# A change to a kernel

A Trainium2 kernel in raw Bass. Each change is traced through the code before it is run; then its result is given, and at the end why.

## The inputs

From the reference program:

~~~python
D_MODEL = 1024
BATCH = 1
SEQ = 256
DEPTH = 1
C_CONV = D_MODEL
K_CONV = 31
HEAD_DIM = 64
N_HEADS = D_MODEL // HEAD_DIM
N_KV_HEADS = N_HEADS // 8
GROUP = N_HEADS // N_KV_HEADS
WINDOW = 128
Q_BLOCK = 128
N_EXPERTS = 32
TOP_K = 4
D_FF = D_MODEL
SWIGLU_LIMIT = 7.0
SWIGLU_ALPHA = 1.702
MOE_BLOCK = 128
EPS = 1e-5
N_GLU = 2 * C_CONV
N_Q = N_HEADS * HEAD_DIM
N_KV = N_KV_HEADS * HEAD_DIM
N_GATE = 2 * D_MODEL
N_IN = N_GLU + N_Q + 2 * N_KV + N_GATE
kernel_name = "hybrid_conformer_swa_sink_alibi_moe"
_drawn_inputs = setup_inputs
def setup_inputs(seed: int = 0) -> dict:
    key = jax.random.key(seed)
    ks = jax.random.split(key, 26)
    f = jnp.float32
    nrm = lambda k, shape, s: jax.random.normal(k, shape, f) * s
    D, F, E = D_MODEL, D_FF, N_EXPERTS
    return {
        "x": nrm(ks[0], (BATCH, SEQ, D), 1.0),
        "g_mix": 1.0 + nrm(ks[1], (D,), 0.05),
        "w_in": nrm(ks[2], (D, N_IN), D ** -0.5),
        "b_in": nrm(ks[3], (N_IN,), 0.02),
        "conv_w": nrm(ks[4], (K_CONV, C_CONV), K_CONV ** -0.5),
        "conv_b": nrm(ks[5], (C_CONV,), 0.02),
        "conv_ln_g": 1.0 + nrm(ks[6], (C_CONV,), 0.05),
        "conv_ln_b": nrm(ks[7], (C_CONV,), 0.02),
        "w_conv_out": nrm(ks[8], (C_CONV, D), C_CONV ** -0.5),
        "b_conv_out": nrm(ks[9], (D,), 0.02),
        "attn_sinks": nrm(ks[10], (N_HEADS,), 0.5),
        "w_attn_out": nrm(ks[11], (N_Q, D), N_Q ** -0.5),
        "b_attn_out": nrm(ks[12], (D,), 0.02),
        "w_out": nrm(ks[13], (D, D), D ** -0.5),
        "g_ffn": 1.0 + nrm(ks[14], (D,), 0.05),
        "w_router": nrm(ks[15], (D, E), D ** -0.5),
        "b_router": nrm(ks[16], (E,), 0.01),
        "w_gate": nrm(ks[17], (E, D, F), D ** -0.5),
        "b_gate": nrm(ks[18], (E, F), 0.02),
        "w_up": nrm(ks[19], (E, D, F), D ** -0.5),
        "b_up": nrm(ks[20], (E, F), 0.02),
        "w_down": nrm(ks[21], (E, F, D), F ** -0.5),
        "b_down": nrm(ks[22], (E, D), 0.02),
        "g_final": 1.0 + nrm(ks[23], (D,), 0.05),
    }
def setup_inputs(seed=0):
    import zlib
    import numpy as np
    out = dict(_drawn_inputs(seed))
    spreads = {}
    factors = {'conv_ln_b': 3.074, 'b_gate': 6.501, 'b_up': 8.0, 'b_down': 6.139}
    for name, (base, spread) in spreads.items():
        noise = np.random.default_rng([zlib.crc32(name.encode()), seed]).standard_normal(out[name].shape)
        drawn = base * np.exp(spread * noise) if base else spread * noise
        out[name] = __import__('jax').numpy.asarray(drawn.astype(out[name].dtype))
    for name, factor in factors.items():
        out[name] = (out[name] * factor).astype(out[name].dtype)
    return out
~~~

## The kernel

This version passes the check below. Parts that the changes do not touch are left out, as marked.

~~~python
import concourse.bass as bass
from concourse import mybir
from contextlib import ExitStack
P = 128
D = 1024
T = 256
TT = T // P
C = D // P
KTAPS = 31
HD = 64
NH = 16
GROUP = 8
NE = 32
TOPK = 4
CAP = 64
# ... lines 16 to 18 left out
SCALE = HD ** -0.5
SLOPES = [2.0 ** (-8.0 * (h + 1) / NH) for h in range(NH)]
# ... lines 21 to 25 left out
PIECE = 2048
COLS = PIECE // C
KPP = PIECE // D
N_GLU, N_Q, N_KV = 2 * D, D, 2 * 2 * HD
GLU_COLS = [off + COLS * i for i in range(D // COLS) for off in (0, D)]
IN_COLS = GLU_COLS + [N_GLU + COLS * i for i in range((N_Q + N_KV + 2 * D) // COLS)]
NZ = len(IN_COLS)
N_GLUP = len(GLU_COLS)
N_QP = N_Q // COLS
KV_PIECE = N_GLUP + N_QP
GATE0 = KV_PIECE + 1
NO = D // COLS
NW = D // (P * KPP)
CONV0 = NZ
ATTN0 = NZ + NO
WOUT0 = NZ + 2 * NO
FRONT = WOUT0 + NW
# ... lines 43 to 46 left out
VEC = {}
# ... lines 48 to 50 left out
    VEC[_name] = (_row, _n // P)
    _row += _n // P
VROWS = _row
def build(nc, t_in, out):
# ... lines 55 to 57 left out
    X = mybir.AxisListType.X
    ctx = ExitStack()
    with ctx:
        def sb(name, shape, dt=f32):
            return ctx.enter_context(nc.sbuf_tensor(name, shape, dt))
        def sem(name):
            return ctx.enter_context(nc.semaphore(name))
        ring = sb("ring", [P, SLOTS, PIECE])
        x = sb("x_tok", [P, TT, D])
        xh = sb("x_normed", [P, TT, D])
        hT = sb("hT", [P, C, T])
        u = sb("u_padded", [P, C, KTAPS - 1 + T])
        cv = sb("conv_out", [P, C, T])
        gates = sb("gates", [P, 2 * C, T])
        qT = sb("qT", [P, C, T])
        kdup = sb("kT_both_halves", [P, 2, T])
# ... lines 74 to 77 left out
        pt = attn[:, 6 * 4 * P:].rearrange("p (k s) -> p k s", k=3)
# ... lines 79 to 81 left out
        vecs = sb("vectors", [P, VROWS])
# ... lines 83 to 85 left out
        ident = sb("ident", [P, P])
        ones = sb("ones", [P, P])
        ones_h = sb("ones_bf16", [P, P], bf16)
        before = sb("strictly_before", [P, P], bf16)
        ndist = sb("minus_distance", [P, 2 * P])
        iota = sb("slot_iota", [P, 2, CAP])
        sinks = sb("sinks", [P, NH])
        brt = sb("b_router", [P, NE])
        wrt = sb("w_router", [P, C, NE])
        eps = sb("eps", [P, 1])
        ss = sb("sums_of_squares", [P, 3, TT])
        std = sb("stds", [P, 2, TT])
        rstd = sb("rstds", [P, 2, TT])
# ... lines 99 to 102 left out
        sinks8 = sb("sinks_over_scale", [P, NH])
# ... lines 104 to 124 left out
                ap = ap.rearrange("p (a b) -> p a b", a=dims[0])
            if len(dims) == 3:
                ap = ap.rearrange("p (a b c) -> p a b c", a=dims[0], b=dims[1])
            return ap
# ... lines 129 to 135 stand in the diff
        wT = vT[0:NE, :]
        more = [spare[:], over(hT, 0, PIECE), over(u, 0, PIECE), attn[:, 0:PIECE], attn[:, PIECE:2 * PIECE],
                over(qT, 0, PIECE)]
        gmin, sig, uclip, hidden = (over(gates, 512 * k, 512) for k in range(4))
        actT, xg, xT, yb = over(gates, 2048, 4, 2, CAP), over(gates, 2560, 512), over(gates, 3072, 4, 2, CAP), over(gates, 3584, 512)
        bdown = over(cv, 0, D)
        sel = over(cv, 1024, TT, CAP)
        selw = over(cv, 1152, TT, 2 * CAP)
        swT = over(cv, 1408, TT, P)
        bsel = over(cv, 1664, CAP)
        bgate, bup = rows_d[0:NE, :], rows_d[NE:2 * NE, :]
        gfin = glu_work
        ysum = xh
        tab = over(gates, 0, EXTRA, (PASSES - 1) * NE)
        tab2 = over(gates, 1536, EXTRA, (PASSES - 1) * NE)
        rel = over(kdup, 0, PASSES - 1, NE)
        pos, blockno, eids, zero96, enum = (over(kdup, 96, 96), over(kdup, 192, EXTRA), over(kdup, 208, EXTRA),
                                            over(kdup, 224, 96), over(kdup, 320, NE))
# ... lines 154 to 159 stand in the diff
        further_full = [sem(f"further_full{i}") for i in range(MPE)]
        slot_full = [sem(f"slot_full{i}") for i in range(SLOTS)]
        piece_done = sem("piece_done")
        consts = sem("consts")
        u_zero, u_ready = sem("u_zero"), sem("u_ready")
        squares, squares_dve, stds = sem("squares"), sem("squares_dve"), sem("stds")
        z_out, gates_on = sem("z_out"), sem("gates_on")
        ln_sq, ln_std, ln_sig = sem("ln_sq"), sem("ln_std"), sem("ln_sig")
        exps, pt_out, ot_out = sem("exps"), sem("pt_out"), sem("ot_out")
        vecsT, cwT, xTp = sem("vecsT"), sem("cwT"), sem("xTp")
        vtr, s_done, pt_done, pv_done, ln_mean, ln_var = (sem("vtr"), sem("s_done"), sem("pt_done"), sem("pv_done"),
                                                          sem("ln_mean"), sem("ln_var"))
        hfT_done, logit_done, rank_done = sem("hfT_done"), sem("logit_done"), sem("rank_done")
        dve = sem("dve_step")
# ... lines 174 to 184 stand in the diff
        gmin_ready, sig_ready, act_steps, act_ready = sem("gmin_ready"), sem("sig_ready"), sem("act_steps"), sem("act_ready")
        actT_done, actT_out, yb_out = sem("actT_done"), sem("actT_out"), sem("yb_out")
        y_done, ysum_ready = sem("y_done"), sem("ysum_ready")
        def vec(name, c, rows=slice(0, P)):
            return vecs[rows, VEC[name][0] + c:VEC[name][0] + c + 1]
        def by_cols(n):
            return ring[:, n % SLOTS, :].rearrange("p (c n) -> p c n", c=C)
        def by_rows(n):
            return ring[:, n % SLOTS, :].rearrange("p (k n) -> p k n", k=KPP)
        def arrived(eng, n, later=0):
            eng.wait_ge(slot_full[n % SLOTS], 16 * (n // SLOTS + 1) + 16 * later)
        def moe_slot(m):
            s = m % MSLOTS
            if s < SLOTS:
                return by_rows(FRONT + s)
            return more[s - SLOTS].rearrange("p (k n) -> p k n", k=KPP)
# ... lines 201 to 210 left out
        def _(sp):
            sp.dma_start(x[:], t_in["x"].rearrange("a (t p) d -> p (a t) d", p=P)).then_inc(x_loaded, 16)
            sp.wait_ge(vecs_loaded, 16 * (len(VEC) + 1))
            def fetch(n, dst, src):
                if n >= SLOTS:
                    sp.wait_ge(piece_done, n - SLOTS + 1)
                sp.dma_start(dst, src).then_inc(slot_full[n % SLOTS], 16)
# ... lines 218 to 248 left out
            def expert_pieces(b, r, cycle):
                for j in range(MPE):
                    if isinstance(b, int) and b * MPE + j < MSLOTS:
                        continue
                    sp.wait_ge(piece_done, b * MPE + (FRONT + j - MSLOTS + 1))
# ... lines 254 to 257 left out
            with sp.If(NE < n_blocks):
                sp.wait_ge(ov_ready, 1)
                sp.wait_ge(piece_done, FRONT + NE * MPE)
                with sp.Fori(NE, NBLK) as b:
                    with sp.If(b < n_blocks):
                        e = sp.value_load(eid_i[0:1, bass.ds(b - NE, 1)], min_val=0, max_val=NE - 1)
                        for j in range(MPE):
                            sp.wait_ge(piece_done, b * MPE + (FRONT + j - MPE + 1))
# ... lines 266 to 271 left out
        def _(pool):
            own = [0]
            def step(ins):
                own[0] += 1
                ins.then_inc(consts, 1)
                pool.wait_ge(consts, own[0])
# ... lines 278 to 282 left out
            pool.memset(u[:, :, 0:KTAPS - 1], 0.0).then_inc(u_zero, 1)
            pool.dma_start(sinks[:], t_in["attn_sinks"].partition_broadcast(P)).then_inc(small_loaded, 16)
            pool.dma_start(brt[:], t_in["b_router"].partition_broadcast(P)).then_inc(small_loaded, 16)
# ... lines 286 to 305 left out
            for rows in (slice(0, NE), slice(NE, 2 * NE)):
                step(pool.affine_select(out=ehot[rows, 0:NE], in_=ehot[rows, 0:NE], compare_op=ALU.not_equal, fill=1.0,
                                        base=0, pattern=[[-1, NE]], channel_multiplier=1))
            pool.wait_ge(u_zero, 1)
            for i in range(N_GLUP // 2):
                pool.wait_ge(z_out, 2 * i + 2)
                pool.tensor_tensor(u[:, 2 * i:2 * i + 2, KTAPS - 1:], u[:, 2 * i:2 * i + 2, KTAPS - 1:],
                                   sigb[:, i % 2], ALU.mult).then_inc(u_ready, 1)
            pool.wait_ge(cwT, 1)
            pool.dma_start(bgate, t_in["b_gate"]).then_inc(bgu_loaded, 16)
            pool.dma_start(bup, t_in["b_up"]).then_inc(bgu_loaded, 16)
        @block.scalar
        def _(act):
# ... lines 319 to 333 stand in the diff
                for j in range(2):
                    last = act.activation(dst[j], bank[n % 3][:, j * T:(j + 1) * T], func,
                                          bias=vec("b_in", IN_COLS[n] // P + j))
                return last.then_inc(z_out, 1)
            for i in range(N_GLUP // 2):
                evacuate(2 * i, [u[:, 2 * i + j, KTAPS - 1:] for j in range(2)])
                if i >= 2:
                    act.wait_ge(u_ready, i - 1)
                act.wait_ge(piece_done, 2 * i + 2)
                for j in range(2):
                    last = act.activation(sigb[:, i % 2, j, :], bank[(2 * i + 1) % 3][:, j * T:(j + 1) * T], ACT.Sigmoid,
                                          bias=vec("b_in", IN_COLS[2 * i + 1] // P + j))
                last.then_inc(z_out, 1)
            for i in range(N_QP):
                evacuate(N_GLUP + i, [qT[:, 2 * i + j, :] for j in range(2)])
            act.wait_ge(piece_done, KV_PIECE + 1)
            for g in range(2):
                rows = slice(g * HD, (g + 1) * HD)
                act.activation(kdup[rows, g, :], bank[KV_PIECE % 3][rows, 0:T], ACT.Identity,
                               bias=vec("b_in", IN_COLS[KV_PIECE] // P, rows))
            act.activation(vT[:], bank[KV_PIECE % 3][:, T:2 * T], ACT.Identity,
                           bias=vec("b_in", IN_COLS[KV_PIECE] // P + 1)).then_inc(z_out, 1)
            act.wait_ge(z_out, KV_PIECE + 1)
            for g in range(2):
                act.dma_start(kdup[(1 - g) * HD:(2 - g) * HD, g, :], kdup[g * HD:(g + 1) * HD, g, :]).then_inc(k_swapped, 16)
            def gate_piece(i):
                evacuate(GATE0 + i, [gates[:, 2 * i + j, :] for j in range(2)])
            def transposed_probs(q):
                if q >= 1:
# ... lines 363 to 375 stand in the diff
                for j in range(4):
                    for n, (lo, hi) in enumerate(((0, P), (P, 3 * P))):
                        act.activation(sc[:, q % 2, j, lo:hi], sc[:, q % 2, j, lo:hi], ACT.Exp, scale=SCALE,
                                       bias=sneg[:, q % 2, n, j:j + 1], accum_out=ssum[:, q % 2, n, j:j + 1])
                act.activation(ssnk[:, q % 2], ssnk[:, q % 2], ACT.Exp).then_inc(exps, 1)
            for i in range(4):
                gate_piece(i)
            exponentials(0)
# ... lines 384 to 407 stand in the diff
            act.dma_start(bdown[0:NE, :], t_in["b_down"]).then_inc(bdown_loaded, 16)
            act.dma_start(gfin, t_in["g_final"].partition_broadcast(P)).then_inc(gfin_loaded, 16)
            def copy_xg(k):
                act.wait_ge(gathered, k + 1)
                act.activation(xg, G[:], ACT.Copy).then_inc(xg_out, 1)
            def moe_block(b, off):
                act.wait_ge(gmin_ready, b + 1)
                act.activation(sig, gmin, ACT.Sigmoid, scale=ALPHA).then_inc(sig_ready, 1)
                copy_xg(b + (off + 1))
                act.wait_ge(actT_done, b + 1)
                act.activation(actT, A[:].rearrange("p (k h s) -> p k h s", k=4, h=2), ACT.Copy).then_inc(actT_out, 1)
                act.wait_ge(swT_done, b + 2)
                act.activation(swT, B[:, 0:T].rearrange("p (t s) -> p t s", t=TT), ACT.Copy).then_inc(swT_out, 1)
                act.wait_ge(piece_done, b * MPE + (FRONT + 3 * NW))
                act.activation(yb, DN[:], ACT.Copy).then_inc(yb_out, 1)
# ... lines 423 to 425 left out
            act.wait_ge(n_ready, 1)
            n_blocks = act.value_load(nblk_i[0:1, 0:1], min_val=NE, max_val=NBLK)
            with act.If(NE < n_blocks):
                copy_xg(NE + 1)
# ... lines 430 to 436 stand in the diff
            def step(ins):
# ... lines 438 to 448 stand in the diff
            dv.wait_ge(stds, 1)
            step(dv.reciprocal(rstd[:, 0, :], std[:, 0, :]))
            for t in range(TT):
                dv.tensor_scalar(xh[:, t, :], x[:, t, :], rstd[:, 0, t:t + 1], None, ALU.mult).then_inc(xh_ready, 1)
            g0 = VEC["g_mix"][0]
            for i in range(4):
                dv.wait_ge(xTp, i + 1)
                dv.tensor_tensor(hT[:, 2 * i:2 * i + 2, :], bank[i][:].rearrange("p (c t) -> p c t", c=2),
                                 vecs[:, g0 + 2 * i:g0 + 2 * i + 2].unsqueeze(2).to_broadcast([P, 2, T]),
                                 ALU.mult).then_inc(hT_ready, 1)
            cb = VEC["conv_b"][0]
            dv.wait_ge(cwT, 1)
            dv.tensor_copy(cw[:], bank[7][:, 0:C * KTAPS].rearrange("p (c k) -> p c k", c=C)).then_inc(cw_out, 1)
            dv.wait_ge(small_loaded, 48)
            step(dv.tensor_scalar(sinks8[:], sinks[:], 1.0 / SCALE, None, ALU.mult))
            dv.wait_ge(cw_out, 1)
            with dv.Fori(0, C // 2) as i:
                dv.wait_ge(u_ready, i + 1)
                for k in range(KTAPS):
                    for j in range(2):
                        src = u[:, bass.ds(2 * i + j, 1), k:k + T].rearrange("p a t -> p (a t)")
                        dst = cv[:, bass.ds(2 * i + j, 1), :].rearrange("p a t -> p (a t)")
                        w = cw[:, bass.ds(2 * i + j, 1), k:k + 1].rearrange("p a t -> p (a t)")
                        if k == 0:
                            ins = dv.tensor_scalar(dst, src, w, vecs[:, bass.ds(cb + 2 * i + j, 1)], ALU.mult, ALU.add)
                        else:
                            dv.wait_ge(taps, 2 * KTAPS * i + 2 * k + j - 1)
                            ins = dv.scalar_tensor_tensor(dst, src, w, dst, ALU.mult, ALU.add)
# ... lines 477 to 491 stand in the diff
                                                   bank[4 + j // 2][:, (j % 2) * T:(j % 2 + 1) * T], ALU.mult, ALU.add)
# ... lines 493 to 502 stand in the diff
                step(dv.tensor_tensor(ssum[:, q % 2], ssum[:, q % 2], ssnk[:, q % 2], ALU.add))
                step(dv.reciprocal(ssum[:, q % 2], ssum[:, q % 2]))
                for n, (lo, hi) in enumerate(((0, P), (P, 3 * P))):
                    last = dv.tensor_tensor(sc[:, q % 2, :, lo:hi], sc[:, q % 2, :, lo:hi],
                                            ssum[:, q % 2, n, :].unsqueeze(2).to_broadcast([P, 4, hi - lo]), ALU.mult)
                last.then_inc(p_ready, 1)
            def out_piece(k, i):
                n = (CONV0, ATTN0)[k] + i
                dv.wait_ge(piece_done, n + 1)
                dv.wait_ge(gates_on, 1)
                for j in range(2):
                    c = 2 * i + j
                    last = dv.scalar_tensor_tensor(gates[:, k * C + c, :], bank[n % 3][:, j * T:(j + 1) * T],
                                                   vec(("b_conv_out", "b_attn_out")[k], c), gates[:, k * C + c, :],
                                                   ALU.add, ALU.mult)
                last.then_inc(y_out, 1)
            def further_blocks():
                NP = PASSES - 1
                own = [0]
                def step(ins):
                    own[0] += 1
                    ins.then_inc(ov_step, 1)
                    dv.wait_ge(ov_step, own[0])
# ... lines 526 to 537 left out
                def picked(dst, values):
                    step(dv.tensor_tensor(tab2, tab, values.unsqueeze(1).to_broadcast([P, EXTRA, NP * NE]), ALU.mult))
                    step(dv.reduce_sum(dst, tab2, axis=X))
                relf = rel.rearrange("p a b -> p (a b)")
                for t in range(TT):
                    for k in range(NP):
                        last = dv.tensor_scalar(rel[:, k, :], rank[:, t, 0:NE], -float(CAP * (k + 1)), None, ALU.add)
# ... lines 545 to 552 left out
                step(last)
                picked(eids, relf)
                step(dv.tensor_scalar(ehot[:, NE:NBLK], eids[0:2 * NE, :], epart[:, 0:1], None, ALU.is_equal))
                dv.tensor_copy(eid_i[:], eids).then_inc(ov_ready, 1)
# ... lines 557 to 567 stand in the diff
            for c in range(C):
                last = dv.tensor_scalar(cen[:, c, :], cen[:, c, :], vec("conv_ln_g", c), vec("conv_ln_b", c), ALU.mult, ALU.add)
            last.then_inc(ln_z, 1)
            divide(1)
            dv.wait_ge(ln_sig, 1)
            dv.tensor_tensor(cen[:], cen[:], sq, ALU.mult).then_inc(silu_ready, 1)
            mask_and_max(2)
            divide(2)
            mask_and_max(3)
            out_piece(0, 0)
            divide(3)
            for i in range(1, NO):
                out_piece(0, i)
            for i in range(NO):
                out_piece(1, i)
# ... lines 583 to 610 stand in the diff
            fourth = m8[:, :, TOPK - 1:TOPK].to_broadcast([P, TT, NE])
            dv.tensor_tensor(eq, L, fourth, ALU.is_equal)
            step(dv.tensor_tensor(gt, L, fourth, ALU.is_gt))
            for t in range(TT):
                step(dv.tensor_tensor_scan(cum[:, t, :], eq[:, t, :], eq[:, t, :], 0.0, ALU.add, ALU.max))
            step(dv.reduce_sum(quota[:, 0, :], gt, axis=X))
            step(dv.tensor_tensor(cum, cum, quota[:, 0, :].unsqueeze(2).to_broadcast([P, TT, NE]), ALU.add))
            step(dv.scalar_tensor_tensor(tmp, cum, float(TOPK), eq, ALU.is_le, ALU.mult))
            step(dv.tensor_tensor(member[:], gt, tmp, ALU.add))
            dv.tensor_copy(member_h[:], member[:]).then_inc(member_ready, 1)
            dv.wait_ge(le_exp, 1)
            step(dv.tensor_tensor(le, le, member[:], ALU.mult))
            step(dv.reduce_sum(quota[:, 1, :], le, axis=X))
            step(dv.reciprocal(quota[:, 2, :], quota[:, 1, :]))
            dv.wait_ge(consts, 18)
            step(dv.tensor_tensor(wts[:, :, 0:NE], le, quota[:, 2, :].unsqueeze(2).to_broadcast([P, TT, NE]), ALU.mult))
# ... lines 627 to 637 left out
            def tokensT(b, k):
# ... lines 639 to 641 left out
                dv.tensor_tensor(xT, G[:].rearrange("p (k h s) -> p k h s", k=4, h=2), ge, ALU.mult).then_inc(xT_ready, 1)
            def moe_block(b, off):
# ... lines 644 to 649 left out
                dv.wait_ge(piece_done, b * MPE + (FRONT + NW))
                dv.tensor_scalar(gmin, A[:], LIMIT, None, ALU.min).then_inc(gmin_ready, 1)
                dv.wait_ge(sig_ready, b + 1)
                dv.tensor_tensor(gmin, gmin, sig, ALU.mult).then_inc(act_steps, 1)
                dv.wait_ge(piece_done, b * MPE + (FRONT + 2 * NW))
                dv.tensor_scalar(uclip, B[:], LIMIT, -LIMIT, ALU.min, ALU.max).then_inc(act_steps, 1)
                dv.wait_ge(act_steps, 2 * b + 2)
                dv.scalar_tensor_tensor(hidden, uclip, 1.0, gmin, ALU.add, ALU.mult).then_inc(act_ready, 1)
# ... lines 658 to 663 left out
            step(dv.reduce_sum(nblk_f[:, 0:1], flag[:].rearrange("p a b -> p (a b)"), axis=X))
            dv.tensor_scalar(nblk_i[:], nblk_f[:, 0:1], float(NE), None, ALU.add).then_inc(n_ready, 1)
            tokensT(0, 0)
            dv.wait_ge(swT_done, 1)
            dv.tensor_copy(wT, bank[5][0:NE, 0:T]).then_inc(wT_out, 1)
# ... lines 669 to 676 left out
                    with dv.If(b < n_blocks):
                        moe_block(b, 1)
            for t in range(TT):
                dv.wait_ge(y_done, t + 1)
# ... lines 681 to 693 stand in the diff
            pe.wait_ge(consts, 2)
            pe.wait_ge(vecs_loaded, 16 * (len(VEC) + 1))
            pe.transpose(bank[6][:, 0:VROWS], vrows[:], ident[0:VROWS, 0:VROWS]).then_inc(vecsT, 1)
            for c in range(C):
                last = pe.transpose(bank[7][:, c * KTAPS:(c + 1) * KTAPS], cwrows[:, c * P:(c + 1) * P],
                                    ident[0:KTAPS, 0:KTAPS])
            last.then_inc(cwT, 1)
            def transpose_x(banks, done):
                for i in range(4):
                    for j in range(2):
                        for t in range(TT):
                            c = 2 * i + j
                            last = pe.transpose(bank[banks[i]][:, j * T + t * P:j * T + (t + 1) * P],
                                                xh[:, t, c * P:(c + 1) * P], ident[:])
                    last.then_inc(done, 1)
            pe.wait_ge(xh_ready, TT)
            transpose_x((0, 1, 2, 3), xTp)
            pe.wait_ge(hT_ready, 4)
            def project(n, src):
                arrived(pe, n)
                if n >= 3:
                    m = n - 3
                    if m < NZ:
                        pe.wait_ge(z_out, m + 1)
                    else:
                        pe.wait_ge(y_out, m - NZ + 1)
                w = by_cols(n)
                for j in range(2):
                    for c in range(C):
# ... lines 723 to 819 stand in the diff
            pe.matmul(bank[4][:, NE:2 * NE], before[:], member_h[:, 1, :], start=False, stop=True)
            pe.matmul(bank[4][:, 2 * NE:3 * NE], ones_h[:], member_h[:, 0, :], start=True, stop=False)
            pe.matmul(bank[4][:, 2 * NE:3 * NE], ones_h[:], member_h[:, 1, :], start=False, stop=True).then_inc(rank_done, 1)
            def gather(k):
                pe.wait_ge(sel_ready, k + 1)
                for t in range(TT):
                    for h in range(2):
                        last = pe.matmul(G[h * CAP:(h + 1) * CAP, :], sel[:, t, :], xh[:, t, h * 512:(h + 1) * 512],
                                         start=(t == 0), stop=(t == TT - 1))
                last.then_inc(gathered, 1)
            def tokensT(k):
                pe.wait_ge(xg_out, k + 1)
                for i in range(4):
                    last = pe.transpose(G[:, i * P:(i + 1) * P], xg[:, i * P:(i + 1) * P], ident[:])
                last.then_inc(xT_done, 1)
            def scatter(ends=False):
                for t in range(TT):
                    for h in range(2):
                        rows = slice(h * CAP, (h + 1) * CAP)
# ... lines 839 to 841 left out
            def product(dst, first, piece, lhs, bias):
                if bias is not None:
                    rows = slice(0, NE) if bias is bgate else slice(NE, 2 * NE)
# ... lines 845 to 847 left out
                for i in range(NW):
# ... lines 849 to 854 left out
                    last.then_inc(piece_done, 1)
# ... lines 856 to 872 left out
            def moe_block(b, off, piece):
# ... lines 874 to 880 left out
                product(B, NW, piece, lambda c: xT[:, c % 4, c // 4, :], bup)
# ... lines 882 to 888 left out
                for i in range(4):
                    last = pe.transpose(A[:, i * P:(i + 1) * P], hidden[:, i * P:(i + 1) * P], ident[:])
# ... lines 891 to 893 left out
                for t in range(TT):
                    last = pe.transpose(B[:, t * P:(t + 1) * P], selw[:, t, :], ident[:])
                last.then_inc(swT_done, 1)
# ... lines 897 to 902 stand in the diff
            last.then_inc(swT_done, 1)
            tokensT(0)
            pe.wait_ge(bgu_loaded, 32)
# ... lines 906 to 917 left out
_ORDER = ["x", "g_mix", "w_in", "b_in", "conv_w", "conv_b", "conv_ln_g", "conv_ln_b", "w_conv_out", "b_conv_out",
          "attn_sinks", "w_attn_out", "b_attn_out", "w_out", "g_ffn", "w_router", "b_router", "w_gate", "b_gate",
# ... lines 920 to 934 left out
~~~

## The check

Each version is built for the chip and then run in the instruction-level simulator with its race detector on. The run must end, and the outputs must be finite and agree with the reference within bounds. A version can fail by a data race, a semaphore race, a deadlock, NaN or inf, wrong values, a read of memory that it has not written, or a refusal by the build. The simulator fills memory that was never written with NaN and refuses most reads of bytes that still belong to an earlier tile.

## Change 1, to the kernel above

~~~diff
--- before.py
+++ after.py
@@ -129,7 +129,7 @@
         cen = cv
         sq = over(u, 0, C, T)
         glu_work = sigb[:].rearrange("p a b c -> p (a b c)")
-        ln_means, ln_stds, ln_rstds = (glu_work[:, k * T:(k + 1) * T] for k in range(3))
+        ln_means, ln_stds, ln_rstds, ln_sums = (glu_work[:, k * T:(k + 1) * T] for k in range(4))
         oT = qT
         hfT = cv
         rt = over(kdup, 0, 6 * TT, NE).rearrange("p (k t) e -> p k t e", k=6)
@@ -154,6 +154,7 @@
         bank = [ctx.enter_context(nc.psum_tensor(f"bank{i}", [P, 512], f32)) for i in range(8)]
         Y = [[bank[2 * t + h] for h in range(2)] for t in range(TT)]
         A, B, G, DN = bank[4], bank[5], bank[6], bank[7]
+        ROUTER_BANKS = ((0, 1), (2, 7))
         x_loaded, vecs_loaded, small_loaded, k_swapped = sem("x_loaded"), sem("vecs_loaded"), sem("small_loaded"), sem("k_swapped")
         bgu_loaded, bdown_loaded, gfin_loaded, out_stored = sem("bgu_loaded"), sem("bdown_loaded"), sem("gfin_loaded"), sem("out_stored")
         moe_full = [sem(f"moe_full{i}") for i in range(MSLOTS)]
@@ -174,11 +175,12 @@
         vecs_out, cw_out, xh_ready, hT_ready, v_out = sem("vecs_out"), sem("cw_out"), sem("xh_ready"), sem("hT_ready"), sem("v_out")
         taps = sem("taps")
         s_masked, p_ready = sem("s_masked"), sem("p_ready")
-        ln_cen, ln_z, silu_ready = sem("ln_cen"), sem("ln_z"), sem("silu_ready")
+        ln_cen, ln_z, silu_ready, sums_ready = sem("ln_cen"), sem("ln_z"), sem("silu_ready"), sem("sums_ready")
+        residual_done = sem("residual_done")
         y_out, mixed_ready, xnew_ready = sem("y_out"), sem("mixed_ready"), sem("xnew_ready")
         hfT_ready, le_ready, member_ready, rtr_ready, wT_out = (sem("hfT_ready"), sem("le_ready"), sem("member_ready"),
                                                                 sem("rtr_ready"), sem("wT_out"))
-        le_exp = sem("le_exp")
+        le_exp, rstd_ready = sem("le_exp"), sem("rstd_ready")
         n_ready, ov_ready, ov_step = sem("n_ready"), sem("ov_ready"), sem("ov_step")
         sel_ready, gathered, xg_out, xT_done, xT_ready = sem("sel_ready"), sem("gathered"), sem("xg_out"), sem("xT_done"), sem("xT_ready")
         selw_ready, swT_done, swT_out = sem("selw_ready"), sem("swT_done"), sem("swT_out")
@@ -319,15 +321,13 @@
             for name, (row, n) in VEC.items():
                 act.dma_start(vrows[row:row + n, :], t_in[name].rearrange("(c p) -> c p", p=P)).then_inc(vecs_loaded, 16)
             act.dma_start(cwrows, t_in["conv_w"]).then_inc(vecs_loaded, 16)
-            def token_stds(k, junk, data, ready, count):
-                act.preload_act_table(ACT.Sqrt)
-                act.wait_ge(ready, count)
-                act.activation(junk[:, 0, :], data[:, 0, :], ACT.Square, accum_out=ss[:, k, 0:1]).then_inc(squares, 1)
-                act.wait_ge(squares, k + 1)
-                act.wait_ge(squares_dve, k + 1)
-                act.activation(std[:, k % 2, :], ss[:, k, :], ACT.Sqrt, scale=1.0 / D, bias=eps[:, 0:1]).then_inc(stds, 1)
             act.wait_ge(consts, 3)
-            token_stds(0, xh, x, x_loaded, 16)
+            act.preload_act_table(ACT.Sqrt)
+            act.wait_ge(x_loaded, 16)
+            act.activation(xh[:, 0, :], x[:, 0, :], ACT.Square, accum_out=ss[:, 0, 0:1]).then_inc(squares, 1)
+            act.wait_ge(squares, 1)
+            act.wait_ge(squares_dve, 1)
+            act.activation(std[:, 0, :], ss[:, 0, :], ACT.Sqrt, scale=1.0 / D, bias=eps[:, 0:1]).then_inc(stds, 1)
             act.wait_ge(vecs_out, 1)
             def evacuate(n, dst, func=ACT.Identity):
                 act.wait_ge(piece_done, n + 1)
@@ -363,13 +363,12 @@
                     act.wait_ge(pv_done, q)
                 for k in range(3):
                     act.wait_ge(pt_done, 3 * q + k + 1)
-                    act.activation(pt[:, k, :], bank[6 + (3 * q + k) % 2][:], ACT.Copy).then_inc(pt_out, 1)
+                    act.activation(pt[:, k, :], bank[6 + k % 2][:], ACT.Copy).then_inc(pt_out, 1)
+            def attention_out(q):
                 act.wait_ge(pv_done, q + 1)
-                g, par = q // 2, q % 2
-                rows = slice(par * HD, (par + 1) * HD)
                 for n in range(TT):
-                    last = act.activation(oT[rows, 4 * g:4 * g + 4, n * P:(n + 1) * P],
-                                          bank[3 + n][rows, :].rearrange("p (j q) -> p j q", j=4), ACT.Copy)
+                    last = act.activation(oT[:, 2 * q:2 * q + 2, n * P:(n + 1) * P],
+                                          bank[6 + n][:, 0:T].rearrange("p (c s) -> p c s", c=2), ACT.Copy)
                 last.then_inc(ot_out, 1)
             def exponentials(q):
                 act.wait_ge(s_masked, q + 1)
@@ -384,24 +383,35 @@
             act.wait_ge(ln_cen, 1)
             act.wait_ge(u_ready, N_GLUP // 2)
             act.activation(sq, cen[:], ACT.Square).then_inc(ln_sq, 1)
+            gate_piece(4)
             exponentials(1)
-            gate_piece(4)
+            gate_piece(5)
             act.wait_ge(ln_var, 1)
             act.activation(ln_stds, bank[7][:, 0:T], ACT.Sqrt, scale=1.0 / D, bias=eps[:, 0:1]).then_inc(ln_std, 1)
             transposed_probs(0)
-            gate_piece(5)
             act.wait_ge(ln_z, 1)
             act.activation(sq, cen[:], ACT.Sigmoid).then_inc(ln_sig, 1)
             gate_piece(6)
+            attention_out(0)
             transposed_probs(1)
             exponentials(2)
             gate_piece(7)
-            transposed_probs(2)
+            attention_out(1)
             act.wait_ge(z_out, NZ)
             act.activation(gates[:], gates[:], ACT.Sigmoid).then_inc(gates_on, 1)
+            transposed_probs(2)
             exponentials(3)
+            attention_out(2)
             transposed_probs(3)
-            token_stds(1, xh, x, xnew_ready, 1)
+            attention_out(3)
+            act.preload_act_table(ACT.Sqrt)
+            for t in range(TT):
+                act.wait_ge(xnew_ready, t + 1)
+                act.activation(xh[:, t, :], x[:, t, :], ACT.Square, accum_out=ss[:, 1, t:t + 1]).then_inc(squares, 1)
+            act.wait_ge(squares, 1 + TT)
+            act.activation(std[:, 1, :], ss[:, 1, :], ACT.Sqrt, scale=1.0 / D, bias=eps[:, 0:1]).then_inc(stds, 1)
+            act.wait_ge(rstd_ready, 1)
+            act.activation(xh[:, 0, :], x[:, 0, :], ACT.Copy, scale=rstd[:, 1, 0:1]).then_inc(xh_ready, 1)
             act.preload_act_table(ACT.Exp)
             act.wait_ge(le_ready, 1)
             act.activation(rt[:, 4], rt[:, 4], ACT.Exp).then_inc(le_exp, 1)
@@ -430,7 +440,13 @@
                 with act.Fori(NE, NBLK) as b:
                     with act.If(b < n_blocks):
                         moe_block(b, 1)
-            token_stds(2, xh, x, xnew_ready, TT + 1)
+            act.preload_act_table(ACT.Sqrt)
+            for t in range(TT):
+                act.wait_ge(xnew_ready, TT + t + 1)
+                act.activation(xh[:, t, :], x[:, t, :], ACT.Square, accum_out=ss[:, 2, t:t + 1]).then_inc(squares, 1)
+                act.wait_ge(squares, 2 + TT + t)
+                act.activation(std[:, 0, t:t + 1], ss[:, 2, t:t + 1], ACT.Sqrt, scale=1.0 / D,
+                               bias=eps[:, 0:1]).then_inc(stds, 1)
         @block.vector
         def _(dv):
             own = [0]
@@ -438,11 +454,9 @@
                 own[0] += 1
                 ins.then_inc(dve, 1)
                 dv.wait_ge(dve, own[0])
-            def squares_of_second_tile(k):
-                dv.scalar_tensor_tensor(xh[:, 1, :], x[:, 1, :], 1.0, x[:, 1, :], ALU.mult, ALU.mult,
-                                        accum_out=ss[:, k, 1:2]).then_inc(squares_dve, 1)
             dv.wait_ge(x_loaded, 16)
-            squares_of_second_tile(0)
+            dv.scalar_tensor_tensor(xh[:, 1, :], x[:, 1, :], 1.0, x[:, 1, :], ALU.mult, ALU.mult,
+                                    accum_out=ss[:, 0, 1:2]).then_inc(squares_dve, 1)
             dv.wait_ge(vecsT, 1)
             dv.tensor_copy(vecs[:], bank[6][:, 0:VROWS]).then_inc(vecs_out, 1)
             dv.wait_ge(vecs_out, 1)
@@ -477,15 +491,14 @@
                         ins.then_inc(taps, 1)
             dv.wait_ge(taps, C * KTAPS)
             def mask_and_max(q):
-                g, par = q // 2, q % 2
-                h0 = g * GROUP + par
+                heads = slice(4 * q, 4 * q + 4)
                 dv.wait_ge(s_done, q + 1)
                 if q == 0:
                     dv.wait_ge(consts, 10)
                 if q >= 2:
                     dv.wait_ge(pt_done, 3 * (q - 1))
                 for j in range(4):
-                    slope = SLOPES[h0 + 2 * j] / SCALE
+                    slope = SLOPES[4 * q + j] / SCALE
                     dv.scalar_tensor_tensor(sc[:, q % 2, j, 0:P], ndist[:, P:2 * P], slope,
                                             bank[3][:, j * P:(j + 1) * P], ALU.mult, ALU.add)
                     last = dv.scalar_tensor_tensor(sc[:, q % 2, j, P:3 * P], ndist[:], slope,
@@ -493,10 +506,10 @@
                 step(last)
                 dv.reduce_max(smax[:, 0, :], sc[:, q % 2, :, 0:P], axis=X)
                 step(dv.reduce_max(smax[:, 1, :], sc[:, q % 2, :, P:3 * P], axis=X))
-                snk = sinks8[:, h0:h0 + 7:2].unsqueeze(1).to_broadcast([P, 2, 4])
+                snk = sinks8[:, heads].unsqueeze(1).to_broadcast([P, 2, 4])
                 step(dv.tensor_tensor(smax[:], smax[:], snk, ALU.max))
                 step(dv.tensor_scalar(sneg[:, q % 2], smax[:], -SCALE, None, ALU.mult))
-                snk = sinks[:, h0:h0 + 7:2].unsqueeze(1).to_broadcast([P, 2, 4])
+                snk = sinks[:, heads].unsqueeze(1).to_broadcast([P, 2, 4])
                 dv.tensor_tensor(ssnk[:, q % 2], sneg[:, q % 2], snk, ALU.add).then_inc(s_masked, 1)
             def divide(q):
                 dv.wait_ge(exps, q + 1)
@@ -557,11 +570,14 @@
             dv.wait_ge(vtr, 1)
             dv.tensor_copy(v[:], bank[6][:, 0:T].rearrange("p (t c) -> p t c", t=TT)).then_inc(v_out, 1)
             mask_and_max(0)
+            dv.reduce_sum(ln_sums, cv[:].rearrange("p c t -> p t c"), axis=X).then_inc(sums_ready, 1)
             dv.wait_ge(ln_mean, 1)
             step(dv.tensor_scalar(ln_means, bank[7][:, 0:T], 1.0 / D, None, ALU.mult))
             dv.tensor_tensor(cen[:], cv[:], ln_means.unsqueeze(1).to_broadcast([P, C, T]), ALU.subtract).then_inc(ln_cen, 1)
+            mask_and_max(1)
             divide(0)
-            mask_and_max(1)
+            dv.wait_ge(ln_sq, 1)
+            dv.reduce_sum(ln_sums, sq.rearrange("p c t -> p t c"), axis=X).then_inc(sums_ready, 1)
             dv.wait_ge(ln_std, 1)
             step(dv.reciprocal(ln_rstds, ln_stds))
             step(dv.tensor_tensor(cen[:], cen[:], ln_rstds.unsqueeze(1).to_broadcast([P, C, T]), ALU.mult))
@@ -583,28 +599,32 @@
                 dv.wait_ge(y_out, NO + i + 1)
                 dv.tensor_tensor(gates[:, 2 * i:2 * i + 2, :], gates[:, 2 * i:2 * i + 2, :],
                                  gates[:, C + 2 * i:C + 2 * i + 2, :], ALU.add).then_inc(mixed_ready, 1)
-            dv.wait_ge(piece_done, FRONT)
-            for t in range(TT):
+            g1 = VEC["g_ffn"][0]
+            for t in range(TT):
+                if t == 0:
+                    dv.wait_ge(residual_done, 1)
+                else:
+                    dv.wait_ge(piece_done, FRONT)
                 for h in range(2):
                     last = dv.tensor_tensor(x[:, t, h * 512:(h + 1) * 512], x[:, t, h * 512:(h + 1) * 512],
                                             bank[3 + 2 * t + h][:], ALU.add)
                 last.then_inc(xnew_ready, 1)
-            dv.wait_ge(xnew_ready, 2)
-            squares_of_second_tile(1)
+                for i in range(2):
+                    dv.wait_ge(hfT_done, 2 * t + i + 1)
+                    dv.tensor_tensor(hfT[:, 4 * i:4 * i + 4, t * P:(t + 1) * P],
+                                     bank[ROUTER_BANKS[t][i]][:].rearrange("p (c s) -> p c s", c=4),
+                                     vecs[:, g1 + 4 * i:g1 + 4 * i + 4].unsqueeze(2).to_broadcast([P, 4, P]),
+                                     ALU.mult).then_inc(hfT_ready, 1)
             dv.wait_ge(stds, 2)
-            step(dv.reciprocal(rstd[:, 1, :], std[:, 1, :]))
-            for t in range(TT):
-                dv.tensor_scalar(xh[:, t, :], x[:, t, :], rstd[:, 1, t:t + 1], None, ALU.mult).then_inc(xh_ready, 1)
-            g1 = VEC["g_ffn"][0]
-            for i in range(4):
-                dv.wait_ge(hfT_done, i + 1)
-                dv.tensor_tensor(hfT[:, 2 * i:2 * i + 2, :], bank[(0, 1, 2, 7)[i]][:].rearrange("p (c t) -> p c t", c=2),
-                                 vecs[:, g1 + 2 * i:g1 + 2 * i + 2].unsqueeze(2).to_broadcast([P, 2, T]),
-                                 ALU.mult).then_inc(hfT_ready, 1)
+            dv.reciprocal(rstd[:, 1, :], std[:, 1, :]).then_inc(rstd_ready, 1)
+            dv.wait_ge(rstd_ready, 1)
+            dv.tensor_scalar(xh[:, 1, :], x[:, 1, :], rstd[:, 1, 1:2], None, ALU.mult).then_inc(xh_ready, 1)
             L, gt, eq, cum, le, tmp = logits[:], rt[:, 0], rt[:, 1], rt[:, 2], rt[:, 4], rt[:, 5]
-            dv.wait_ge(logit_done, 1)
-            step(dv.tensor_tensor(L, bank[3][:, 0:TT * NE].rearrange("p (t e) -> p t e", t=TT),
-                                  brt[:].unsqueeze(1).to_broadcast([P, TT, NE]), ALU.add))
+            dv.wait_ge(logit_done, TT)
+            for t in range(TT):
+                last = dv.scalar_tensor_tensor(L[:, t, :], bank[3][:, t * NE:(t + 1) * NE], rstd[:, 1, t:t + 1], brt[:],
+                                               ALU.mult, ALU.add)
+            step(last)
             dv.max(m8[:, 0, :], L[:, 0, :])
             step(dv.max(m8[:, 1, :], L[:, 1, :]))
             dv.tensor_tensor(le, L, m8[:, :, 0:1].to_broadcast([P, TT, NE]), ALU.subtract).then_inc(le_ready, 1)
@@ -681,13 +701,12 @@
                 for h in range(2):
                     last = dv.tensor_tensor(x[:, t, h * 512:(h + 1) * 512], x[:, t, h * 512:(h + 1) * 512], Y[t][h][:], ALU.add)
                 last.then_inc(xnew_ready, 1)
+            dv.wait_ge(gfin_loaded, 16)
             dv.wait_ge(xnew_ready, 2 * TT)
-            dv.wait_ge(gfin_loaded, 16)
-            squares_of_second_tile(2)
-            dv.wait_ge(stds, 3)
-            dv.reciprocal(rstd[:, 0, :], std[:, 0, :]).then_inc(vecs_out, 1)
-            dv.wait_ge(vecs_out, 2)
-            for t in range(TT):
+            for t in range(TT):
+                dv.wait_ge(stds, 3 + t)
+                dv.reciprocal(rstd[:, 0, t:t + 1], std[:, 0, t:t + 1]).then_inc(rstd_ready, 1)
+                dv.wait_ge(rstd_ready, 2 + t)
                 dv.scalar_tensor_tensor(ysum[:, t, :], x[:, t, :], rstd[:, 0, t:t + 1], gfin, ALU.mult, ALU.mult).then_inc(ysum_ready, 1)
         @block.tensor
         def _(pe):
@@ -723,97 +742,119 @@
                         last = pe.matmul(bank[n % 3][:, j * T:(j + 1) * T], w[:, c, j * P:(j + 1) * P], src[:, c, :],
                                          start=(c == 0), stop=(c == C - 1))
                 last.then_inc(piece_done, 1)
+            def head(q, j):
+                return slice(j % 2 * HD, (j % 2 + 1) * HD), 2 * q + j // 2
             def scores(q):
-                g, par = q // 2, q % 2
-                rows = slice(par * HD, (par + 1) * HD)
                 if q == 0:
                     pe.wait_ge(k_swapped, 32)
                 else:
                     pe.wait_ge(s_masked, q)
-                if q >= 2:
-                    pe.wait_ge(ot_out, q - 1)
                 for j in range(4):
-                    pe.matmul(bank[3][:, j * P:(j + 1) * P], qT[rows, 4 * g + j, 0:P], kdup[rows, g, 0:P],
+                    rows, c = head(q, j)
+                    pe.matmul(bank[3][:, j * P:(j + 1) * P], qT[rows, c, 0:P], kdup[rows, q // 2, 0:P],
                               start=True, stop=True)
                 for j in range(4):
-                    last = pe.matmul(bank[4 + j // 2][:, (j % 2) * T:(j % 2 + 1) * T], qT[rows, 4 * g + j, P:T],
-                                     kdup[rows, g, :], start=True, stop=True)
+                    rows, c = head(q, j)
+                    last = pe.matmul(bank[4 + j // 2][:, (j % 2) * T:(j % 2 + 1) * T], qT[rows, c, P:T],
+                                     kdup[rows, q // 2, :], start=True, stop=True)
                 last.then_inc(s_done, 1)
-            def attend(q):
-                g, par = q // 2, q % 2
-                rows = slice(par * HD, (par + 1) * HD)
+            def turn_probs(q):
                 pe.wait_ge(p_ready, q + 1)
+                if q >= 1:
+                    pe.wait_ge(ot_out, q)
                 for k in range(3):
-                    if 3 * q + k >= 2:
-                        pe.wait_ge(pt_out, 3 * q + k - 1)
+                    if k == 2:
+                        pe.wait_ge(pt_out, 3 * q + 1)
                     for j in range(4):
-                        last = pe.transpose(bank[6 + (3 * q + k) % 2][:, j * P:(j + 1) * P],
+                        last = pe.transpose(bank[6 + k % 2][:, j * P:(j + 1) * P],
                                             sc[:, q % 2, j, k * P:(k + 1) * P], ident[:])
                     last.then_inc(pt_done, 1)
-                if q < 3:
-                    pe.wait_ge(s_masked, q + 2)
+            def attend(q):
                 pe.wait_ge(pt_out, 3 * q + 3)
-                kv = slice(g * HD, (g + 1) * HD)
-                pe.matmul(bank[3][rows, :], v[:, 0, kv], pt[:, 0, :], start=True, stop=True)
-                pe.matmul(bank[4][rows, :], v[:, 0, kv], pt[:, 1, :], start=True, stop=False)
-                pe.matmul(bank[4][rows, :], v[:, 1, kv], pt[:, 2, :], start=False, stop=True).then_inc(pv_done, 1)
-            for n in range(GATE0):
+                kv = slice(q // 2 * HD, (q // 2 + 1) * HD)
+                for dst, keys, k, start, stop in ((6, 0, 0, True, True), (7, 0, 1, True, False), (7, 1, 2, False, True)):
+                    for par in range(2):
+                        probs = pt[:, k, :].rearrange("p (c two s) -> p c two s", c=2, two=2)[:, :, par, :]
+                        last = pe.matmul(bank[dst][par * HD:(par + 1) * HD, 0:T], v[:, keys, kv], probs,
+                                         start=start, stop=stop)
+                last.then_inc(pv_done, 1)
+            def sum_over_partitions(done):
+                pe.matmul(bank[7][:, 0:T], ones[:], ln_sums, start=True, stop=True).then_inc(done, 1)
+            for n in range(GATE0 + 1):
                 project(n, hT)
             pe.wait_ge(z_out, GATE0)
-            pe.wait_ge(cw_out, 1)
+            pe.wait_ge(vecs_out, 1)
             for t in range(TT):
                 last = pe.transpose(bank[6][:, t * P:(t + 1) * P], vT[:, t * P:(t + 1) * P], ident[:])
             last.then_inc(vtr, 1)
             scores(0)
-            for i in range(4):
+            for i in range(1, 4):
                 project(GATE0 + i, hT)
-            pe.wait_ge(taps, C * KTAPS)
-            for c in range(C):
-                last = pe.matmul(bank[7][:, 0:T], ones[:], cv[:, c, :], start=(c == 0), stop=(c == C - 1))
-            last.then_inc(ln_mean, 1)
             scores(1)
+            pe.wait_ge(cw_out, 1)
+            pe.wait_ge(sums_ready, 1)
+            sum_over_partitions(ln_mean)
             project(GATE0 + 4, hT)
-            pe.wait_ge(ln_sq, 1)
-            for c in range(C):
-                last = pe.matmul(bank[7][:, 0:T], ones[:], sq[:, c, :], start=(c == 0), stop=(c == C - 1))
-            last.then_inc(ln_var, 1)
+            project(GATE0 + 5, hT)
+            pe.wait_ge(sums_ready, 2)
+            sum_over_partitions(ln_var)
             pe.wait_ge(v_out, 1)
             pe.wait_ge(ln_std, 1)
+            turn_probs(0)
+            project(GATE0 + 6, hT)
             attend(0)
             scores(2)
-            project(GATE0 + 5, hT)
-            project(GATE0 + 6, hT)
+            turn_probs(1)
+            project(GATE0 + 7, hT)
             attend(1)
             scores(3)
-            project(GATE0 + 7, hT)
-            attend(2)
             pe.wait_ge(silu_ready, 1)
             project(CONV0, cen)
+            turn_probs(2)
             project(CONV0 + 1, cen)
+            attend(2)
+            turn_probs(3)
+            project(CONV0 + 2, cen)
             attend(3)
-            project(CONV0 + 2, cen)
             project(CONV0 + 3, cen)
             pe.wait_ge(ot_out, 4)
             for i in range(NO):
                 project(ATTN0 + i, oT)
-            for i in range(NW):
+            def residual(t, i):
                 arrived(pe, WOUT0 + i)
                 pe.wait_ge(mixed_ready, i + 1)
                 for k in range(KPP):
-                    for t in range(TT):
-                        for h in range(2):
-                            last = pe.matmul(bank[3 + 2 * t + h][:], gates[:, 2 * i + k, t * P:(t + 1) * P],
-                                             by_rows(WOUT0 + i)[:, k, h * 512:(h + 1) * 512],
-                                             start=(i == 0 and k == 0), stop=(i == NW - 1 and k == KPP - 1))
-                last.then_inc(piece_done, 1)
-            pe.wait_ge(xh_ready, 2 * TT)
-            transpose_x((0, 1, 2, 7), hfT_done)
-            pe.wait_ge(hfT_ready, 4)
-            for t in range(TT):
+                    for h in range(2):
+                        last = pe.matmul(bank[3 + 2 * t + h][:], gates[:, 2 * i + k, t * P:(t + 1) * P],
+                                         by_rows(WOUT0 + i)[:, k, h * 512:(h + 1) * 512],
+                                         start=(i == 0 and k == 0), stop=(i == NW - 1 and k == KPP - 1))
+                return last
+            def turn_new_x(t):
+                pe.wait_ge(xnew_ready, t + 1)
+                for i in range(2):
+                    for j in range(4):
+                        c = 4 * i + j
+                        last = pe.transpose(bank[ROUTER_BANKS[t][i]][:, j * P:(j + 1) * P],
+                                            x[:, t, c * P:(c + 1) * P], ident[:])
+                    last.then_inc(hfT_done, 1)
+            def router_logits(t):
+                pe.wait_ge(hfT_ready, 2 * t + 2)
                 for c in range(C):
                     last = pe.matmul(bank[3][:, t * NE:(t + 1) * NE], hfT[:, c, t * P:(t + 1) * P], wrt[:, c, :],
                                      start=(c == 0), stop=(c == C - 1))
-            last.then_inc(logit_done, 1)
+                last.then_inc(logit_done, 1)
+            for i in range(NW):
+                last = residual(0, i)
+            last.then_inc(residual_done, 1)
+            for i in range(NW):
+                last = residual(1, i)
+                last.then_inc(piece_done, 1)
+                if i == 1:
+                    turn_new_x(0)
+                if i == 2:
+                    router_logits(0)
+            turn_new_x(1)
+            router_logits(1)
             pe.wait_ge(member_ready, 1)
             pe.matmul(bank[4][:, 0:NE], before[:], member_h[:, 0, :], start=True, stop=True)
             pe.matmul(bank[4][:, NE:2 * NE], ones_h[:], member_h[:, 0, :], start=True, stop=False)
@@ -897,6 +938,7 @@
                 pe.wait_ge(actT_out, b + 1)
                 product(DN, 2 * NW, piece, lambda c: actT[:, c % 4, c // 4, :], None)
             pe.wait_ge(rtr_ready, 1)
+            pe.wait_ge(xh_ready, 2 * TT)
             gather(0)
             for t in range(TT):
                 last = pe.transpose(bank[5][0:NE, t * P:(t + 1) * P], wts[:, t, 0:NE], ident[:])
~~~

### Trace

1. The diff, in its order.
 - `ln_sums`: the fourth quarter of `glu_work`. `ROUTER_BANKS`: banks 0, 1, 2, 7.
 - New semaphores `sums_ready`, `residual_done`, `rstd_ready`; `vecs_out` loses its second increment.
 - ACT: the three `token_stds` calls are written out; `attention_out` is split from `transposed_probs`; gate pieces are reordered; ACT writes `xh[:, 0]`.
 - DVE: heads 4q to 4q+3 per group; two `reduce_sum`; per-tile residual and router operand; `rstd` folded into the logits; final norm per tile.
 - PE: new head mapping, `turn_probs`/`attend` on banks 6 and 7, one-matmul layer-norm sums, split residual, early router.

2. Constants: COLS=256, KPP=2, N_GLUP=8, KV_PIECE=12, GATE0=13, NZ=21, NO=NW=4, CONV0=21, ATTN0=25, WOUT0=29, FRONT=33. `sigb` is indexed `[:, i % 2, j, :]` over T, so `glu_work` has 4T columns and `ln_sums` fits. DVE reaches `u_ready` 4 before writing it, so Pool's reads of `sigb` are finished.

3. Layer-norm sums. `cv` is complete at `taps` 248. The first `reduce_sum` gives `sums_ready` 1; PE also waits `cw_out` before bank 7. DVE waits `ln_mean`, so its second write of `ln_sums` follows PE's read. That write also waits `ln_sq`; PE waits `sums_ready` 2, and bank 7's mean was read before `ln_cen`. ACT's sigmoid over `sq` follows `ln_z`, behind `ln_var` and the second sum. An all-ones matmul over per-partition sums equals the old accumulation. Closed.

4. Head mapping. Head 4q+j sits in chunk `2*q + j // 2`, half `j % 2`, KV head q//2. Slopes and sinks use 4q+j. Transposed columns are j = 2c+par, so `[:, :, par, :]` selects chunk c; outputs land on half par, columns c·128+s. `attention_out(q)` writes chunks 2q and 2q+1 of `oT`, which is `qT`; only `scores(q)` read them, and it precedes `pv_done` q+1. Values agree.

5. Attention banks. `turn_probs(q)`: k=0 in bank 6, k=1 in bank 7, k=2 in bank 6 after `pt_out` 3q+1. `attend(q)` waits `pt_out` 3q+3 before overwriting both. The next `turn_probs` waits `ot_out` q, after ACT's reads. For q=0, `v_out` frees bank 6 and `ln_std` frees bank 7. The two `par` groups begin in different quadrants of bank 7, so per-quadrant clearing, as the Trainium skill's PSUM page describes it, leaves the other group alone. The moving operand is [128, 2, 128] against 256 output columns: equal counts, and a strided moving pattern is expressible.

6. Does alternating row halves in one bank matter? `scores` writes bank 3 for j=0 from rows 0:64, then j=1 from rows 64:128; banks 4 and 5 do likewise. Formerly one group used a single half. The Trainium skill's PSUM page says different row tiles must not write the same bank and quadrant concurrently, and that this raises a collision on silicon. Column ranges are disjoint, and both writes are on PE's queue, where its tensor-engine page says matmuls start and end in program order. That does not remove the overlap, so the chip hazard is real and stays open. Whether the detector treats two writes of one engine this way is not settled by the printed lines.

7. Deadlock trace, first part. PE: projects 0 to 13, `vtr`, `scores(0)`, projects 14 to 16, where 16 needs `z_out` 14 from gate 0. `scores(1)` needs `s_masked` 1. Then mean, project 17 (`z_out` 15) and 18 (`z_out` 16). ACT has gates 0 to 3, exponentials 0, square, gate 4 (piece 17), exponentials 1, gate 5 (piece 18). DVE reaches mask 1 after `ln_cen`, then divide 0 and the second sum. No cycle.

8. Middle and last. `turn_probs(0)` and `transposed_probs(0)` pair; project 19 feeds gate 6. `attention_out(0)` follows `attend(0)`; `turn_probs(1)` waits `ot_out` 1 and `p_ready` 2. Mask 2 needs `s_done` 3, which `scores(2)` gave, and `pt_done` 3. Gate 7 needs project 20, after `turn_probs(1)`, served earlier on ACT. `turn_probs(2)` needs divide 2, before mask 3. `turn_probs(3)` needs divide 3, after `out_piece(0, 0)`, for which project 21 and `gates_on` exist; ACT is by then past `attention_out(2)`. Project 24 needs `y_out` 1. It runs through.

9. Residual. `residual(0, i)` needs all four output pieces before piece 29 is released. With `fetch` waiting for `n - SLOTS + 1`, this needs SLOTS ≥ 4; the value is left out. Later loads into ring slots wait on `piece_done`, which the second pass raises after both reads. Hidden reload waits for `attn`, `u` and `qT` cannot be checked.

10. Router. DVE adds banks 3 and 4 after `residual_done`; PE transposes `x[:, 0]` to banks 0 and 1 after residual pieces 0 and 1 of tile 1. Their previous reads precede `mixed_ready` 4. `router_logits(0)` uses bank 3 after `xnew_ready` 1, while tile 1 accumulates in banks 5 and 6. Tile 1 uses banks 2 and 7; `ot_out` 4 freed bank 7. `hfT_ready` 2 and 4 match the writes, and DVE never needs a later PE step. Tile 1's `start` in bank 3 comes after tile 0's group has ended, so its data survives. The logits get `rstd` per token on partitions, then `brt`: algebraically equal.

11. Counts. `squares`: 1, then 3, then waits of 4 and 5. `stds`: 1, 2, 3, 4. `rstd_ready`: 1, 2, 3, all from DVE. `xh_ready` gets two from DVE early, then one each from ACT and DVE; PE waits for 4, the total. ACT's junk squares into `xh` end before `stds` 2, so both new `xh` writes are ordered. A per-partition `scale` is a legal ACT operand. `gather(0)` now follows `xh_ready` 4.

12. Tail. ACT overwrites `xh[:, t]` after `xnew_ready` 3+t, behind PE's gathers. DVE writes `ysum[:, t]` only after `stds` 3+t, so ACT's work on tile 1 overlaps only tile 0 of `ysum`. Closed.

13. Weighing. Values, counts and waits close on the printed lines. The riskiest new access is the alternating row halves in banks 3 to 5 (step 6): if it counts as a bank conflict, the failure is B. It is closed only partly, by one engine's queue order and disjoint columns. A hidden SLOTS below 4 would hang. The forecast is a pass, with that conflict as the main doubt.

Verdict before the run: it passes the check (chance of passing: 64 in 100).

### Result

The version failed with a data race.

~~~text
PsumBankConflict: PSUM bank conflict (core 0): PE WRITE(bank3) and the earlier PE WRITE(bank3) both use PSUM bank 3, partitions 0-31, and nothing orders them: the earlier instruction is PE instruction #252 and engine PE is only synchronized with PE instructions through #233. PSUM collision: two Tensor Engine matmuls from different row tiles (stationary operands at SBUF partitions 0 and 64, tiling mode 64x128) write the same PSUM bank quadrant (partitions 0-127 and 0-127) without ordering. The PE array runs different row tiles of one tiling mode concurrently; on trn2 this is NRT error 1004 (PSUM_COLLISION) at 4 or more fp32 columns per matmul and silently wrong sums at 1-2 columns.
Prior Instruction I-2734 :  PE Matmult wait:S[k_swapped]>=32 out=[dt.float32@bank3_set:[[512, 128], [1, 128]]] in=[dt.float32@kT_both_halves_set:[[512, 64], [1, 128]], dt.float32@qT_set:[[2048, 64], [1, 128]]] start_tensor_calc=True stop_tensor_calc=True tile_size=(64, 128) tile_position=(0, 0) 
Current Instruction I-2735 :  PE Matmult out=[dt.float32@bank3_set+128:[[512, 128], [1, 128]]] in=[dt.float32@kT_both_halves_set+32768:[[512, 64], [1, 128]], dt.float32@qT_set+131072:[[2048, 64], [1, 128]]] start_tensor_calc=True stop_tensor_calc=True tile_size=(64, 128) tile_position=(64, 0) 
~~~

## Trying a fix

Step 6 found this fault. I-2734 and I-2735 are `scores(0)`'s bank 3 matmuls for j=0 and j=1, whose stationary operands start at partitions 0 and 64. PE is synchronized only through #233, short of #252. Banks 4 and 5 repeat the slip; each needs a completion wait.

~~~diff
--- before.py
+++ after.py
@@ -177,5 +177,5 @@
         s_masked, p_ready = sem("s_masked"), sem("p_ready")
         ln_cen, ln_z, silu_ready, sums_ready = sem("ln_cen"), sem("ln_z"), sem("silu_ready"), sem("sums_ready")
-        residual_done = sem("residual_done")
+        residual_done, even_scored = sem("residual_done"), sem("even_scored")
         y_out, mixed_ready, xnew_ready = sem("y_out"), sem("mixed_ready"), sem("xnew_ready")
         hfT_ready, le_ready, member_ready, rtr_ready, wT_out = (sem("hfT_ready"), sem("le_ready"), sem("member_ready"),
@@ -750,12 +750,16 @@
                 else:
                     pe.wait_ge(s_masked, q)
-                for j in range(4):
-                    rows, c = head(q, j)
-                    pe.matmul(bank[3][:, j * P:(j + 1) * P], qT[rows, c, 0:P], kdup[rows, q // 2, 0:P],
-                              start=True, stop=True)
-                for j in range(4):
-                    rows, c = head(q, j)
-                    last = pe.matmul(bank[4 + j // 2][:, (j % 2) * T:(j % 2 + 1) * T], qT[rows, c, P:T],
-                                     kdup[rows, q // 2, :], start=True, stop=True)
+                for par in range(2):
+                    for j in (par, par + 2):
+                        rows, c = head(q, j)
+                        pe.matmul(bank[3][:, j * P:(j + 1) * P], qT[rows, c, 0:P], kdup[rows, q // 2, 0:P],
+                                  start=True, stop=True)
+                    for j in (par, par + 2):
+                        rows, c = head(q, j)
+                        last = pe.matmul(bank[4 + j // 2][:, (j % 2) * T:(j % 2 + 1) * T], qT[rows, c, P:T],
+                                         kdup[rows, q // 2, :], start=True, stop=True)
+                    if par == 0:
+                        last.then_inc(even_scored, 1)
+                        pe.wait_ge(even_scored, q + 1)
                 last.then_inc(s_done, 1)
             def turn_probs(q):
~~~

Each group now issues both even heads into banks 3, 4 and 5, waits for the last of them, then issues the odd heads. `s_done` still marks the last matmul, and `s_masked` separates one group from the next. `even_scored` rises once per `scores` call, so its waits of 1 to 4 match and cannot block. One more semaphore is needed. The main risk is a later fault in the attention or router part that this stop hid. Chance of passing: 80 in 100.

The patched version passed the check.

The patched version passed, which confirms that a completed wait between the even and odd heads was what the check lacked; it was not run on a chip. The patch cures the fault and keeps the new head mapping. It gives up the overlap of the two row halves within a group: the odd heads' bank 3 writes also wait for the even writes of banks 4 and 5. The run did not test the banks separately.

## Why change 1 failed

The rule is the one in the Trainium skill's PSUM page: different row tiles may not write one bank and quadrant at the same time, and software must order them. Before the change each `scores` call used one row half, and `pe.wait_ge(s_masked, q)` stood between the groups. The fault is one of the chip too: the page measured error 1004 from 4 fp32 columns up, and these writes have 128 or 256.

The trace in hindsight. Step 6 found the exact place and rule, and rightly said that disjoint columns and PE program order do not remove the overlap. Step 13 nevertheless counted those two as a partial defence. Columns do not matter, because the rule is by bank and quadrant. Queue order does not serialise row tiles: the tensor-engine page, in its passage on packing, shows matmuls on different row groups starting about 4 ns apart and running together.

Step 6 left the detector undecided, as the printed lines did not settle it; the message now does. Step 13 forecast a pass with the hazard still open, and its statement that the waits close was false for these writes. The patched version adds the missing wait.

Step 5 holds: `attend` contracts over all 128 rows of `v` and differs only in column tiles, which may share a bank on disjoint partitions.

To carry over. When a change lets matmuls from different row tiles of one tiling mode (operands that start at different partitions, here 0 and 64) follow each other with no completed wait or explicit drain between them, list the PSUM bank and quadrant of each output and require a completed wait or an explicit drain between different row tiles that share one; disjoint columns and PE program order do not replace it.
